# A change to a kernel

A Trainium2 kernel in raw Bass. Each change is traced through the code before it is run; then its result is given, and at the end why.

## The inputs

From the reference program:

~~~python
D_MODEL = 1024
BATCH = 1
SEQ = 256
DEPTH = 2
N_MIXERS = 4
ALPHA = (2 * DEPTH) ** 0.25
BETA = (8 * DEPTH) ** -0.25
LN_EPS = 1e-5
ML_HEADS = 4
ML_DV = D_MODEL // ML_HEADS
ML_DK = ML_DV // 2
ML_CHUNK = 64
ML_IN = 2 * ML_HEADS * ML_DK + 2 * D_MODEL + 4 * ML_HEADS
GLA_HEADS = 4
GLA_DK = D_MODEL // 2 // GLA_HEADS
GLA_DV = D_MODEL // GLA_HEADS
GLA_RANK = 16
GLA_TAU = 16.0
GLA_CHUNK = 32
GLA_IN = 2 * GLA_HEADS * GLA_DK + 2 * D_MODEL + 2 * GLA_RANK
LRU_WIDTH = D_MODEL
LRU_BLOCKS = 4
LRU_BW = LRU_WIDTH // LRU_BLOCKS
CONV_WIDTH = 4
LRU_C = 8.0
LRU_IN = 2 * LRU_WIDTH
MLA_HEADS = 8
MLA_NOPE = 128
MLA_ROPE = 64
MLA_DV = 128
MLA_Q_RANK = 384
MLA_KV_RANK = 256
MLA_IN = MLA_Q_RANK + MLA_KV_RANK + MLA_ROPE
ROPE_THETA = 10000.0
Q_BLOCK = 128
N_EXPERTS = 16
EXPERT_FF = 1024
CAPACITY_FACTOR = 2
N_MLSTM = (DEPTH - 0 + N_MIXERS - 1) // N_MIXERS
N_GLA = (DEPTH - 1 + N_MIXERS - 1) // N_MIXERS
N_LRU = (DEPTH - 2 + N_MIXERS - 1) // N_MIXERS
HEAD_DIM = 64
def setup_inputs(seed=0):
    out = dict(first_inputs(seed))
    for name, value in second_inputs(seed + 1).items():
        if name != "x":
            out[name + "_2"] = value
    for name, value in third_inputs(seed + 2).items():
        if name != "x":
            out[name + "_3"] = value
    return out
def setup_inputs(seed=0):
    import zlib
    import numpy as np
    out = dict(_drawn_inputs(seed))
    spreads = {}
    factors = {'mlstm_norm_g': 3.41,
     'gla_norm_g': 3.893,
     'l0_norm_g_2': 4.005,
     'l0_nsa_gate_b_2': 5.298,
     'l0_cmp_pe_k_2': 8.0,
     'mem_norm_g_2': 8.0,
     'pool_scale_3': 2.822,
     'c_w_in_3': 5.794,
     'c_w_out_3': 5.714,
     'rel_bias_3': 8.0,
     'final_norm_3': 2.789}
    for name, (base, spread) in spreads.items():
        noise = np.random.default_rng([zlib.crc32(name.encode()), seed]).standard_normal(out[name].shape)
        drawn = base * np.exp(spread * noise) if base else spread * noise
        out[name] = jnp.asarray(drawn.astype(out[name].dtype))
    for name, factor in factors.items():
        out[name] = (out[name] * factor).astype(out[name].dtype)
    return out
~~~

## The kernel

This version passes the check below. Parts that the changes do not touch are left out, as marked.

~~~python
import math
from contextlib import ExitStack, contextmanager
import numpy as np
import concourse.bass as bass
from concourse import mybir
F32 = mybir.dt.float32
F32R = mybir.dt.float32r
I32 = mybir.dt.int32
ALU = mybir.AluOpType
ACT = mybir.ActivationFunctionType
AX = mybir.AxisListType.X
P = 128
T = 256
TT = T // P
D = 1024
DC = D // P
BANK = 512
# ... lines 18 to 34 left out
E, CAP, FF = 16, 2 * T // 16, 1024
QUADS = E * CAP // P
EQ = P // CAP
# ... lines 38 to 42 left out
CONV_K = 31
# ... lines 44 to 96 left out
class Machine:
# ... lines 98 to 126 left out
        self.ps = ctx.enter_context(nc.psum_tensor("accumulators", [P, 8, BANK], F32))
# ... lines 128 to 131 left out
        self.block = None
# ... lines 133 to 155 left out
        self.router = self.small[:, 228:228 + DC * CAP].rearrange("p (c e) -> p c e", c=DC)
# ... lines 157 to 161 left out
        self.columns, self.column_start = {}, 488
# ... lines 163 to 166 left out
    def place(self, name, shape, dt=F32, offset=None):
        return self.nc.alloc_sbuf_tensor_at(name, shape, dt, offset=self.at[name] if offset is None else offset)
    def const(self, name, shape=None, rows=P):
        a, n = self.layout[name]
        v = self.cst[0:rows, a:a + n]
        return v
# ... lines 173 to 175 left out
        after = max(self.half_free[slot])
# ... lines 177 to 204 left out
        slot, after = 2 * pair, quarters(pair)
# ... lines 206 to 272 left out
        self.permuted = permuted
# ... lines 274 to 289 left out
    def stage(self, title, *names, joined=False):
        mine, other = self.sets[self.turn], self.sets[1 - self.turn]
        self.turn = 1 - self.turn
        assert len(names) <= SET
        self.stages += 1
        if not joined:
            self.close()
            self.block = self.region.enter_context(self.nc.Block(f"{title}_s{self.stages}", no_gpsimd_drain=True))
            self.xT_made = None
        else:
            self.entries += 4
        entries, before = self.entries, self.stages - 1
        @self.block.gpsimd
        def _(pool):
            if joined:
                pool.wait_ge(self.entered, entries)
            pool.sem_clear(range(other[0].num, other[-1].num + 1))
            pool.sem_inc(self.cleared, 1)
        if joined:
            @self.block.sync
            def _(sp):
                sp.wait_ge(self.cleared, before)
                sp.sem_inc(self.entered, 1)
            @self.block.tensor
            def _(pe):
                pe.wait_ge(self.cleared, before)
            @self.block.scalar
            def _(act):
                act.wait_ge(self.cleared, before)
                act.sem_inc(self.entered, 1)
            @self.block.vector
            def _(dve):
                dve.wait_ge(self.cleared, before)
                dve.sem_inc(self.entered, 1)
        yield self.block, {n: mine[i] for i, n in enumerate(names)}
# ... lines 325 to 335 left out
        self.n, self.stream, self.unit, self.start, self.size, self.buffer, self.after = n, stream, unit, start, size, buffer, after
# ... lines 337 to 370 left out
    def load(self, sp, u, part=None):
# ... lines 372 to 376 left out
        for place, src in self.parts[u][0::2 if u < self.shared else 1]:
            sp.dma_start(place(self.slot(u)), src).then_inc(self.m.slot_loaded[self.slots[u]], 16)
    def load_share(self, pool):
        for stream, u, after, _ in self.m.units:
# ... lines 381 to 400 left out
    def wait_loaded(self, eng, u):
        if u in self.extra:
            eng.wait_ge(self.m.extra_loaded[self.slots[u]], self.full[u])
        else:
            eng.wait_ge(self.m.slot_loaded[self.slots[u]], self.full[u])
            if u < self.shared:
                eng.wait_ge(self.m.share_loaded[u], 16 * len(self.parts[u][1::2]))
            if u in self.halved:
                eng.wait_ge(self.m.slot_loaded[self.slots[u] + 1], self.halved[u])
    def wait_used(self, eng, u):
        eng.wait_ge(self.m.used, self.end[u])
# ... lines 412 to 418 left out
    def __init__(self, m, w, columns, shared=0):
# ... lines 420 to 461 left out
    rows = wd.rearrange("(q e) (p c) n -> q c e p n", e=EQ, p=P)[QUADS - 1]
    ends = [[(lambda slot, k=k: slot[:, k * D:(k + 1) * D], rows[c, e + k]) for k in range(2)] for c in range(DC // 2, DC) for e in range(0, EQ, 2)]
    stream = Stream(m, units + ends, (), len(units), EXTRA)
# ... lines 465 to 474 left out
        last = pe.matmul(out, left[a], right[b], start=(start and i == 0), stop=(stop and i == 2), **kw)
# ... lines 476 to 483 left out
def bview(ap, axis, n):
    u = ap.unsqueeze(axis)
    shape = list(u.shape)
    shape[axis] = n
    return u.to_broadcast(shape)
class RmsTail:
# ... lines 490 to 492 left out
        self.sums = m.small[:, 0:8].rearrange("p (r t h) -> p r t h", r=2, t=TT)
        self.rstd = m.small[:, 8:12].rearrange("p (r t) -> p r t", r=2)
        self.warm = m.small[:, 12:13]
# ... lines 496 to 583 left out
    def vector(self, dve, s, acc, add, last):
# ... lines 585 to 602 left out
        def factor(r, t):
            mean(r, t)
            return root(r, t)
        def diagonal(f, t):
            dve.tensor_scalar(self.diagonal[t], self.m.const("ident"), f, None, ALU.mult).then_inc(s["diagonal_ready"], 1)
        def normed(t):
# ... lines 609 to 611 left out
            dve.scalar_tensor_tensor(x, x, f, self.gain_rows, ALU.mult, ALU.mult).then_inc(s["normed"], 1)
# ... lines 613 to 636 left out
            dve.scalar_tensor_tensor(x, x, f, self.gain_rows[:, BANK:2 * BANK], ALU.mult, ALU.mult).then_inc(s["normed"], 1)
# ... lines 638 to 657 left out
class LateTail(RmsTail):
# ... lines 659 to 661 left out
        self.factor, self.halved = m.small[:, 40:42], m.small[:, 42:44]
# ... lines 663 to 695 left out
    def spread(self, pe, spread):
# ... lines 697 to 740 left out
    def vector(self, dve, s, acc, add, last):
# ... lines 742 to 758 left out
        sums = self.sums
# ... lines 760 to 771 left out
                    dve.tensor_tensor(x, x, self.gain_rows[:, h * BANK:(h + 1) * BANK], ALU.mult).then_inc(s["normed"], 1)
# ... lines 773 to 782 left out
            dve.tensor_scalar(self.diagonal[t], self.m.const("ident"), self.factor[:, t:t + 1], None, ALU.mult).then_inc(s["diagonal_ready"], 1)
# ... lines 784 to 792 left out
class LnTail:
    def __init__(self, m, layer, i, norm, into, scratch=None, eps=1e-5, gain=None, amid=(), ahead=0):
        self.gain, self.amid, self.ahead = gain, dict(amid), ahead
        self.early_pieces = 2 if ahead else 1
        self.m, self.norm, self.into, self.scratch, self.eps = m, norm, into, scratch, eps
        self.g, self.b = (m.columns[f"{k}_{layer}{i}"] for k in ("ln_g", "ln_b"))
        self.stats = m.small[:, 0:24].rearrange("p (t h k) -> p t h k", t=TT, h=2)
        self.mv = m.small[:, 24:28].rearrange("p (t k) -> p t k", t=TT)
        self.rstd, self.shift, self.warm = m.small[:, 28:30], m.small[:, 30:32], m.small[:, 32:33]
# ... lines 802 to 820 left out
    def place(self, t, h):
        return self.m.ps[:, 2 * t + h, :]
# ... lines 823 to 827 left out
    def router_sums(self, pe, s):
        pe.wait_ge(s["router_reduced"], 2)
        pe.matmul(self.m.ps[:, 4, 0:2 * E], self.m.const("ones"), self.reduced, start=True, stop=True).then_inc(s["router_summed"], 1)
    def route(self, pe, s):
# ... lines 832 to 850 left out
        for t in range(TT):
            pe.wait_ge(s["parts_moved"], t + 1)
            pe.matmul(self.logit_sums(t), self.parts[:, t * P:(t + 1) * P], m.const("stack")[:, 0:E], start=True, stop=True).then_inc(s["logits"], 1)
# ... lines 854 to 860 left out
    def tensor(self, pe, s):
        m = self.m
        ident = m.const("ident")
# ... lines 864 to 866 left out
        for h in range(2):
            for t in range(TT):
# ... lines 869 to 872 left out
                for c in range(4 * h, 4 * h + 4):
                    last = pe.transpose(self.both(c)[:, t * P:(t + 1) * P], m.x[:, t, c * P:(c + 1) * P], ident)
# ... lines 875 to 881 stand in the diff
            act.wait_ge(s["var_ready"], t + 1)
            act.activation(self.rstd[:, t:t + 1], self.rstd[:, t:t + 1], ACT.Sqrt).then_inc(s["std_ready"], 1)
        def normed(t, h):
            act.wait_ge(s["shift_ready"], t + 1)
            act.activation(self.half(t, h), self.place(t, h), ACT.Identity, scale=self.rstd[:, t:t + 1],
                           bias=self.shift[:, t:t + 1]).then_inc(s["scalar_normed"], 1)
        if self.into == "router":
            root(0)
            for k, (t, c, n) in enumerate(((0, 0, 4), (0, 4, 4), (1, 0, 4), (1, 4, 2))):
                act.wait_ge(s["turned"], k + 1)
                self.move_rows(act.copy, t, c, n).then_inc(s["scalar_moved"], 1)
            for t in range(TT):
                act.wait_ge(s["parts"], t + 1)
                act.copy(self.parts[:, t * P:(t + 1) * P], m.ps[:, 2 * t, 0:P]).then_inc(s["parts_moved"], 1)
            root(1)
            act.activation(self.warm, m.const("ones")[:, 0:1], ACT.Exp).then_inc(s["warmed"], 1)
            act.wait_ge(s["warmed"], 2)
# ... lines 899 to 909 left out
        if self.into == "mixer":
            if self.gain is not None:
                act.wait_ge(s["gains_made"], 2)
# ... lines 913 to 924 left out
    def centre(self, dve, s):
        link, sums = self.link, self.m.ps[:, 4, 0:2 * E]
        dve.wait_ge(s["router_summed"], 1)
        link(dve.tensor_copy(self.offset, sums[:, E:2 * E]))
        dve.scalar_tensor_tensor(self.weights, bview(sums[:, 0:E], 1, DC), -1.0 / D, self.weights, ALU.mult, ALU.add).then_inc(s["router_centred"], 1)
# ... lines 930 to 942 left out
    def gains(self, dve, s):
        if self.gain is not None:
            for out, x in zip((self.g, self.b), self.plain):
                dve.tensor_tensor(out, x, self.gain, ALU.mult).then_inc(s["gains_made"], 1)
    def normed(self, dve, s, residual=None):
# ... lines 948 to 952 left out
        def stat(t, h):
            if self.into == "router":
# ... lines 955 to 961 stand in the diff
            dve.wait_ge(s["stats"], 2 * t + 2)
            aggregates(dve.bn_aggr(self.mv[:, t, :], self.stats[:, t, :, :]))
            dve.tensor_scalar(self.rstd[:, t:t + 1], self.mv[:, t, 1:2], self.eps, None, ALU.add).then_inc(s["var_ready"], 1)
        def factor(t):
            dve.wait_ge(s["std_ready"], t + 1)
            factors(dve.reciprocal(self.rstd[:, t:t + 1], self.rstd[:, t:t + 1]))
            dve.scalar_tensor_tensor(self.shift[:, t:t + 1], self.mv[:, t, 0:1], -1.0, self.rstd[:, t:t + 1], ALU.mult,
                                     ALU.mult).then_inc(s["shift_ready"], 1)
        if self.into == "router":
            piece(0, 0)
            stat(0, 0)
# ... lines 973 to 982 left out
            for t in range(TT):
                factor(t)
                dve.wait_ge(s["logits"], t + 1)
                dve.scalar_tensor_tensor(self.logits[:, t, :], self.logit_sums(t), self.rstd[:, t:t + 1], self.offset, ALU.mult,
                                         ALU.add).then_inc(s["combined"], 1)
            dve.wait_ge(s["shift_ready"], TT)
# ... lines 989 to 1000 stand in the diff
        def rest(c):
            return dve.tensor_tensor(m.xT_r[:, c, 1, :], self.scratch[:, c, :], m.xT_r[:, c, 0, :].bitcast(F32), ALU.subtract)
        if self.into == "mixer":
            m.xT_made = lambda pe, c: pe.wait_ge(s["vector_moved"], c + 1)
        if self.into == "mixer":
# ... lines 1006 to 1015 left out
class Out:
    def __init__(self, m, stream, chunks, lhs, tail, bank=0, hidden=None):
        self.m, self.stream, self.chunks, self.lhs, self.tail, self.bank, self.hidden = m, stream, chunks, lhs, tail, bank, hidden
        tail.bank = (bank + 4) % 8
    def place(self, t, h):
        return self.m.ps[:, self.bank + 2 * t + h, :]
# ... lines 1022 to 1025 left out
    def product(self, pe, i, t, h, last=False):
# ... lines 1027 to 1080 left out
    def scalar(self, act, s, warm=True):
# ... lines 1082 to 1090 left out
        self.m, self.stream, self.chunks, self.tail = m, stream, chunks, tail
# ... lines 1092 to 1145 left out
def mlstm(m, in_stream, out_stream, tail):
    GATES, Q, K, V, O = 0, 1, 2, 3, 5
    H, ar, w = ML_HEADS, m.arena, m.work
# ... lines 1149 to 1154 left out
    B, M, A, EM = (ar[0:H, a:a + 512].rearrange("p (d t) -> p d t", d=2) for a in (10272, 12320, 11296, 11808))
# ... lines 1156 to 1158 left out
    rows = w[0:H, 4096:4096 + 4 * T].rearrange("p (d k t) -> p d k t", d=2, k=2)
# ... lines 1160 to 1162 left out
    stats, mv, rstd = ([m.small[:, 64 + 18 * h + a:64 + 18 * h + a + n] for h in range(H)] for a, n in ((0, 12), (12, 4), (16, 2)))
    ident, ones = m.const("ident"), m.const("ones")
# ... lines 1165 to 1170 left out
    spread = m.ps[:, 5, :].rearrange("p (d t) -> p d t", d=2)
# ... lines 1172 to 1180 left out
    proj = Projection(m, in_stream, ("gates", "turned", "turned", "head_rows", "head_rows", "row_sigmoid", "row_sigmoid"),
                      {GATES: (G, gb), Q: q, K: keys, V: v_parts[0], V + 1: v_parts[1], O: o[0], O + 1: o[1]})
# ... lines 1183 to 1186 left out
    joined = JoinedOut(m, out_stream, DC, lambda c, t: [x[:, t * P:(t + 1) * P] for x in chunk(c)], tail)
    experts = stream_after(m, out_stream)
    tail.early = True
    with m.stage("mlstm", *proj.names, *joined.names, "exp_in", "exp_out", "gates_ready", "rows_turned", "m_ready", "em_ready", "back_turned",
# ... lines 1191 to 1208 left out
        def _(pe):
# ... lines 1210 to 1242 left out
            def sums(h, d):
# ... lines 1244 to 1492 left out
def moe(m, stream, layer, routed, tail, after_rows, under=None):
    ar = m.arena
    xin = ar[:, 0:4096].rearrange("p (q c n) -> p q c n", q=QUADS, c=DC)
    scatter = ar[:, 8192:9216].rearrange("p (q t) -> p q t", q=QUADS)
# ... lines 1497 to 1511 left out
    ident, ones = m.const("ident"), m.const("ones")
# ... lines 1513 to 1516 left out
    logits = routed.logits
    gate, up, down, turn = (bank_pair(k) for k in (0, 2, 4, 6))
    sums = (2, 6)
    STEP = EQ * DC // 4
# ... lines 1521 to 1528 left out
    tail.then = stream_after(m, stream)
    row_scratch = w[:, 4352:4352 + D]
    after_gains = tail.plain if tail.gain is not None else (tail.g, tail.b)
# ... lines 1532 to 1538 stand in the diff
            sp.wait_ge(m.used, stream.begin)
            stream.load_extra(sp, EXTRA[3])
            sp.wait_ge(s["max_ready"], 1)
            stream.load_extra(sp, EXTRA[1])
            for q in range(QUADS):
# ... lines 1544 to 1556 left out
        def _(pool):
            def diagonals(pool, place, column):
                blocks = place.rearrange("p (c n) -> p c n", c=DC)
                pool.tensor_tensor(blocks, bview(ident, 1, DC), bview(column, 2, P), ALU.mult).then_inc(s["rows_diagonal"], 1)
            stream.wait_used(pool, EXTRA[-1])
            diagonals(pool, row_scratch, routed.g)
            pool.wait_ge(s["rows_spread"], 1)
# ... lines 1564 to 1567 left out
                diagonals(pool, m.norm_rows[:, k, :], after_gains[k])
            if under:
# ... lines 1570 to 1575 stand in the diff
        @block.tensor
        def _(pe):
            def gather(c, place, at):
                for t in range(TT):
                    last = pe.matmul(place, m.x_permuted[:, t, c, :], sel[:, t].rearrange("p e j -> p (e j)")[:, at], start=(t == 0), stop=(t == TT - 1))
                return last
            def gather_first():
                pe.wait_ge(s["sel_ready"], 1)
                pe.wait_ge(s["permuted"], TT)
# ... lines 1585 to 1603 left out
            def scatter_turn():
                pe.wait_ge(s["selg_ready"], TT)
                for q in range(QUADS):
# ... lines 1607 to 1609 left out
                last.then_inc(s["scatter_turned"], 1)
            def summed(q):
# ... lines 1612 to 1624 stand in the diff
                    last = pe.matmul(row_bank[:, half * BANK:(half + 1) * BANK], ones, place[:, half * BANK:(half + 1) * BANK], start=True, stop=True)
                last.then_inc(s["rows_spread"], 1)
            def residual():
                if under:
# ... lines 1629 to 1634 left out
            def last_rows(j):
                for c in (j, j + 1):
# ... lines 1637 to 1641 left out
                    for half in range(2):
                        for e in range(EQ):
                            last = pe.matmul(down[e * CAP:(e + 1) * CAP, half * BANK:(half + 1) * BANK], hT[:, c, e * CAP:(e + 1) * CAP],
                                             stream.slot(first + e // 2)[:, e % 2 * D + half * BANK:e % 2 * D + (half + 1) * BANK],
# ... lines 1646 to 1651 stand in the diff
            last.then_inc(s["aff_turned"], 1)
            m.busy(pe, 2, 13)
# ... lines 1654 to 1659 left out
            for q in range(QUADS):
                for j in range(0, 3 * DC, 2):
                    if q == 0:
# ... lines 1663 to 1671 left out
                        if j == 20:
                            pe.wait_ge(s["rows_applied"], TT)
                            spread_rows(1, row_scratch)
                        if j == 22:
                            pe.wait_ge(s["rows_applied"], 2 * TT)
# ... lines 1677 to 1682 left out
                    if j == DC and q > 0:
                        pe.wait_ge(s["added"], 4 * q)
# ... lines 1685 to 1688 left out
                    if j == 2 * DC:
# ... lines 1690 to 1697 left out
                        pe.wait_ge(s["hT_ready"], q + 1)
# ... lines 1699 to 1726 left out
            pe.wait_ge(s["added"], 4 * QUADS - 4)
# ... lines 1728 to 1730 left out
        def _(act):
# ... lines 1732 to 1741 left out
            for t in range(TT):
                act.activation(m.x_permuted[:, t], m.x[:, t, :].rearrange("p (d c) -> p c d", c=DC), ACT.Identity, scale=routed.rstd[:, t:t + 1],
                               bias=routed.shift[:, t:t + 1]).then_inc(s["permuted"], 1)
            xin_first()
            for t in range(TT):
                act.activation(m.x[:, t, :], m.x[:, t, :], ACT.Identity, scale=routed.rstd[:, t:t + 1],
                               bias=routed.shift[:, t:t + 1]).then_inc(s["normed"], 1)
            for q in range(QUADS):
                stream.wait_used(act, STEP * (3 * q + 1) - 1)
                act.activation(sg, gate, ACT.Silu).then_inc(s["gate_done"], 1)
                if q in (1, 2):
                    act.wait_ge(s["rows_spread"], q + 2)
                    act.copy(m.norm_rows[:, q - 1, :], row_bank).then_inc(m.norm_made, 1)
                if under:
                    under.scalar(act, s, q)
                if q == 0:
                    xin_rest(0)
                    act.wait_ge(s["scatter_turned"], 1)
                    act.copy(scatter[:, 2:4].rearrange("p q t -> p (q t)"), m.ps[:, 7, :]).then_inc(s["scatter_moved"], 1)
                    xin_rest(1)
                if q == QUADS - 1:
# ... lines 1763 to 1769 stand in the diff
            tail.scalar(act, s)
            m.highs(act, stream_after(m, stream).piece(2))
        @block.vector
        def _(dve):
# ... lines 1774 to 1784 left out
            def answer(q, t, h):
                dve.wait_ge(s["summed"], 4 * q + 2 * t + h + 1)
# ... lines 1787 to 1790 left out
            def apply_row(k):
                dve.wait_ge(s["normed"], TT)
                dve.wait_ge(s["rows_spread"], k + 1)
                for t in range(TT):
                    if k == 1:
                        dve.wait_ge(s["rows_applied"], t + 1)
                    dve.tensor_tensor(m.x[:, t, :], m.x[:, t, :], row_bank, (ALU.mult, ALU.add)[k]).then_inc(s["rows_applied"], 1)
            tail.gains(dve, s)
            link(dve.tensor_reduce(rmax, logits, AX, ALU.max))
            dve.tensor_tensor(aff, logits, bview(rmax, 2, E), ALU.subtract).then_inc(s["max_ready"], 1)
# ... lines 1801 to 1803 left out
            dve.tensor_tensor(aff, aff, bview(rsum, 2, E), ALU.mult).then_inc(s["aff_ready"], 1)
# ... lines 1805 to 1839 left out
                dve.tensor_copy(hT.rearrange("p c n -> p (c n)"), turn).then_inc(s["hT_ready"], 1)
# ... lines 1841 to 1856 left out
                dve.tensor_copy(out[:, BANK:2 * BANK], down[:, BANK:2 * BANK]).then_inc(s["vector_half"], 1)
# ... lines 1858 to 1865 left out
def gla(m, in_stream, out_stream, tail):
    LOW, Q, K, V, Z = 0, 1, 2, 3, 5
    H, DK, DV, R = 4, P, 2 * P, GLA_RANK
    ar, w = m.arena, m.work
    q, keys = (ar[:, a:a + 1024].rearrange("p (h t) -> p h t", h=H) for a in (0, 1024))
    v, z = ([ar[:, a + 1024 * p:a + 1024 * p + 1024].rearrange("p (t n) -> p t n", t=TT) for p in range(2)] for a in (2048, 4096))
    B = [ar[:, 6144 + 512 * h:6656 + 512 * h].rearrange("p (d t) -> p d t", d=2) for h in range(H)]
# ... lines 1873 to 1881 left out
    stats, mv, rstd = ([m.small[:, 64 + 18 * h + a:64 + 18 * h + a + n] for h in range(H)] for a, n in ((0, 12), (12, 4), (16, 2)))
    ident, ones = m.const("ident"), m.const("ones")
# ... lines 1884 to 1896 left out
    proj = Projection(m, in_stream, ("low_rank", "turned", "turned", "plain", "plain", "row_silu", "row_silu"),
                      {LOW: lowT, Q: q, K: keys, V: v[0], V + 1: v[1], Z: z[0], Z + 1: z[1]})
# ... lines 1899 to 1906 left out
    joined = JoinedOut(m, out_stream, DC, lambda c, t: [x[:, t * P:(t + 1) * P] for x in chunk(c)], tail)
    experts = stream_after(m, out_stream)
    tail.early = True
    with m.stage("gla", *proj.names, *joined.names, "gate_w_scaled", "bias_ready", "gates_made", "sizes", "negatives", "exp_out", "ln_out", "steps", "sums_ready",
# ... lines 1911 to 2080 left out
        def _(dve):
# ... lines 2082 to 2090 left out
            def sums(h):
# ... lines 2092 to 2190 left out
class MemoryUnder:
# ... lines 2192 to 2196 left out
        self.m, self.a, self.rows, self.tiles = m, a, rows, tiles
# ... lines 2198 to 2298 left out
    def normed(self, dve, s):
# ... lines 2300 to 2337 left out
    def __init__(self, m, stream, kinds, places, cos=None, sin=None, tmp=None, half=(), late=None, homes=None):
        self.homes = homes or [2 * (u % 2) for u in range(len(kinds))]
        self.m, self.stream, self.kinds, self.places, self.late = m, stream, kinds, places, late
        self.cos, self.sin, self.tmp, self.half = cos, sin, tmp, half
# ... lines 2342 to 2356 left out
        m, stream = self.m, self.stream
# ... lines 2358 to 2364 left out
        m, stream, kind = self.m, self.stream, self.kinds[u]
# ... lines 2366 to 2441 left out
        rows = slice(0, HD) if (u, h) in self.half else slice(None)
# ... lines 2443 to 2494 left out
class TokenFactor:
# ... lines 2496 to 2499 left out
        self.factor, self.sums = m.small[:, 300:302], m.small[:, 302:306].rearrange("p (t h) -> p t h", t=TT)
# ... lines 2501 to 2515 left out
            dve.tensor_scalar(self.diagonal[t], self.m.const("ident"), self.factor[:, t:t + 1], None, ALU.mult).then_inc(s["row_diagonal"], 1)
    def spread(self, pe, s):
# ... lines 2518 to 2526 left out
    def __init__(self, q, k, v, rows, gate, high, low, causal=True, out=((6, 384), (7, 384)), own=None, compressed=None):
        self.q, self.k, self.v, self.rows, self.gate, self.high, self.low = q, k, v, rows, gate, high, low
# ... lines 2529 to 2537 left out
class Heads:
# ... lines 2539 to 2545 left out
        self.sums = [m.small[:, 24 * p + 6:24 * p + 12] for p in range(2)]
# ... lines 2547 to 2591 left out
    def exponentials(self, act, s, i):
        u, p = self.units[i], i % 2
        least, sums = self.least[p], self.sums[p]
# ... lines 2595 to 2614 left out
    def weigh(self, dve, s, i, link):
        u, p = self.units[i], i % 2
        sums = self.sums[p]
# ... lines 2618 to 2632 left out
        ident = m.const("ident")
# ... lines 2634 to 2654 left out
    def answer(self, pe, s, i):
# ... lines 2656 to 2658 left out
        joined = u.rows[0] == u.rows[1]
# ... lines 2660 to 2670 left out
        rows = self.out_rows(u)
# ... lines 2672 to 2684 left out
        rows = self.out_rows(u)
# ... lines 2686 to 2689 left out
        rows = self.out_rows(u)
# ... lines 2691 to 2698 left out
        rows = slice(k * HD, (k + 1) * HD)
# ... lines 2700 to 2708 left out
    ar, w = m.arena, m.work
# ... lines 2710 to 2716 left out
    proj = Projection(m, in_stream, ("swapped", "swapped", "late_plain", "late_silu", "swapped", "swapped", "late_plain", "late_silu", "late_half"), places,
                      cos=cos, sin=sin, tmp=m.cst[:, 512:1024].rearrange("p (i t) -> p i t", i=2), half=((NK, 0),), late=late, homes=(0, 2, 4, 0, 2, 0, 2, 0, 2))
# ... lines 2719 to 2987 left out
def odd_layer(m, in_stream, out_stream, a, kvm, cos, sin):
    H = RET_HEADS
# ... lines 2990 to 3004 left out
    stats = m.small[:, 48:72].rearrange("p (t k) -> p t k", t=TT)
# ... lines 3006 to 3019 left out
    with m.stage("odd", *proj.names, *heads.names, *("out_" + n for n in tail.names), "decay_loaded", "ret_scores", "decayed", "out_ready", "var_ready", "std_ready", "shift_ready",
# ... lines 3021 to 3103 left out
        def _(act):
            def normed(h):
# ... lines 3106 to 3209 left out
def ffn(m, gu_stream, down_stream, tail):
# ... lines 3211 to 3225 left out
    with m.stage("ffn", "silu_out", "gate_copied", "gate_summed", "up_copied", "up_summed", "hidden", "hidden_high", "hidden_low", "scaled", "spread", "spread_moved", "rows_normed", *tail.names, joined=True) as (block, s):
# ... lines 3227 to 3272 left out
        def _(act):
# ... lines 3274 to 3276 left out
            for u in range(n):
                m.highs(act, gs.piece(4 * u + 2 + LEAD))
                gs.wait_used(act, 2 * u)
                if u == 0:
                    act.wait_ge(s["spread"], 1)
# ... lines 3282 to 3284 left out
                act.copy(two(gate, u), sides(u, 0)[0]).then_inc(s["gate_copied"], 1)
# ... lines 3286 to 3293 left out
                act.copy(two(prod, u), sides(u, 1)[0]).then_inc(s["up_copied"], 1)
# ... lines 3295 to 3298 left out
        def _(dve):
# ... lines 3300 to 3302 left out
            for u in range(n):
# ... lines 3304 to 3309 left out
                dve.tensor_tensor(two(gate, u), two(gate, u), bview(late.rows_of, 1, 2), ALU.mult).then_inc(s["scaled"], 1)
# ... lines 3311 to 3320 left out
                dve.wait_ge(s["rows_normed"], TT)
            out.vector(dve, s, late.halved)
# ... lines 3323 to 3328 stand in the diff
    ar, w = m.arena, m.work
    gate, value = (ar[:, x:x + 1024].rearrange("p (c t) -> p c t", c=C) for x in (0, 1024))
    zp = ar[:, 2048:2048 + C * (T + 32)].rearrange("p (c t) -> p c t", c=C)
# ... lines 3332 to 3339 stand in the diff
    yT = ar[:, 6272:7296].rearrange("p (c t) -> p c t", c=C)
    halves = [[m.arena_r[:, x:x + 1024].rearrange("p (c t) -> p c t", c=C) for x in xs] for xs in ((0, 2048), (1024, 3200))]
    (pool_high, pool_low), (conv_high, conv_low) = halves
    late = m.late
    lv = [w[:, x:x + (C - max(k - 1, 0)) * (T + OFF)].rearrange("p (c t) -> p c t", t=T + OFF)
          for k, x in enumerate((0, 2304, 1088, 3392, 4352))]
    first_group = (0, 0, 1, 2, 3)
    dm = w[:, 4624:5648].rearrange("p (c t) -> p c t", c=C)
    scale, cb, lg, lb = (m.columns[k] for k in ("pool_scale", "conv_b", "conv_ln_g", "conv_ln_b"))
# ... lines 3349 to 3355 stand in the diff
        return m.ps[:, 6 + c // 2, c % 2 * T:c % 2 * T + T]
    proj = Projection(m, in_stream, ("scaled", "scaled", "scaled"), {GATE: gate, VALUE: value, POOLED: lv[0][:, :, OFF:]}, late.rows_of)
    def lhs(i, t):
# ... lines 3359 to 3365 stand in the diff
        own = {n: s["out_" + n] for n in tail.names}
        def shifted(engine, half, blocks, landed):
            groups = slice(2 * half, 2 * half + 2)
            for b in blocks:
                for k in range(S):
                    engine.dma_start(z4[32 * k:32 * k + 32, groups, b, :], zp[32 * b:32 * b + 32, groups, k:k + SHIFTED]).then_inc(landed, 16)
# ... lines 3372 to 3381 stand in the diff
            in_stream.fill(sp, in_stream.n)
            tail.sync(sp, own)
# ... lines 3384 to 3409 stand in the diff
                    for j in range(J):
                        for b in range(B):
                            last = pe.matmul(conv(c)[32 * b:32 * b + 32, :], taps[:, c, b, j, :], z4[:, c, b, S * j:S * j + T],
                                             start=(j == 0 and c % 2 == 0), stop=(j == J - 1), tile_position=(0, 32 * b), skip_group_check=True)
                last.then_inc(s["conv_done"], 1)
            def chunk(i):
                if i < C:
                    pe.wait_ge(s["pool_low"], i + 1)
                else:
                    pe.wait_ge(s["conv_low"], i - C + 1)
                out.chunk(pe, i)
            for u in range(3):
                for k in range(4):
                    proj.quarter(pe, s, u, k)
# ... lines 3424 to 3431 stand in the diff
            for g in range(C):
                last = pe.matmul(second(g), pw[:, g, :], dm[:, g, :], start=True, stop=True)
# ... lines 3434 to 3436 left out
            pe.wait_ge(s["biased"], C)
# ... lines 3438 to 3443 left out
            pe.wait_ge(s["normed"], 1)
            pe.wait_ge(s["pool_low"], C)
# ... lines 3446 to 3452 left out
            pe.wait_ge(s["conv_low"], C - 1)
            out.finish(pe, own["answered"], lambda: pe.wait_ge(s["conv_low"], C))
            tail.tensor(pe, own)
        @block.scalar
        def _(act):
            for u in range(3):
                for k in range(4):
                    proj.highs(act, u, k)
# ... lines 3461 to 3471 stand in the diff
            act.activation(rstd, m.const("ones")[:, 0:TT], ACT.Sqrt).then_inc(s["silu_warm"], 1)
            out.highs(act, 6)
            act.wait_ge(s["eps_added"], 1)
            act.activation(rstd, rstd, ACT.Sqrt).then_inc(s["std_ready"], 1)
            act.activation(m.small[:, 98:99], m.const("ones")[:, 0:1], ACT.Silu).then_inc(s["silu_warm"], 1)
            out.highs(act, DC)
            act.wait_ge(s["back_turned"], 1)
            for c in range(C):
                act.activation(yT[:, c, :], second(c), ACT.Silu, bias=lb[:, c:c + 1], scale=lg[:, c:c + 1]).then_inc(s["conv_out"], 1)
                act.wait_ge(s["conv_out"], c + 1)
                act.copy(conv_high[:, c, :], yT[:, c, :]).then_inc(s["conv_high"], 1)
            out.scalar(act, own)
        @block.vector
        def _(dve):
            link = chain(dve, s["steps"])
# ... lines 3487 to 3492 stand in the diff
                    if u > 0 and k == 0:
                        if u == 1:
                            late.moved(dve, s["spread"], s["spread_moved"])
                        proj.leave_vector(dve, s, u - 1, None)
                    if (u, k) == (2, 0):
                        dve.wait_ge(s["vector_freed"], proj.vector_count[VALUE])
                        dve.wait_ge(s["sig_out"], 1)
# ... lines 3500 to 3505 stand in the diff
                skip = first_group[k + 1] - first_group[k]
# ... lines 3507 to 3509 left out
            for g in range(C):
                sums = lv[g + 1][:, 0, OFF:]
                link(dve.tensor_tensor(dm[:, g, 0:16], sums[:, 0:16], first[:, g, :], ALU.mult))
# ... lines 3513 to 3523 left out
            dve.wait_ge(s["pool_high"], C)
            low(0)
            dve.wait_ge(s["last_shifted"], 16 * 2 * S)
            dve.wait_ge(s["last_shifted_too"], 16 * 2 * S)
# ... lines 3528 to 3533 left out
            added = [s["eps_added"], 0]
            dve.wait_ge(s["acc_turned"], 1)
            head_normed(dve, link, added, s["std_ready"], lambda t: m.ps[:, 4 + t, :], lambda t: tn[:, t, :], stats, mv, rstd, 1e-6)
            dve.sem_inc(s["normed"], 1)
# ... lines 3538 to 3543 left out
IDX_HEADS, IDX_DIM = 8, 64
# ... lines 3545 to 3582 left out
def selected_attention(m, in_stream, out_stream, tiles, tail):
    QI, INDEX, K, Q, V = 0, 1, (2, 5), (3, 6), (4, 7)
# ... lines 3585 to 3593 left out
    index = places[INDEX] = ar[0:IDX_DIM + IDX_HEADS, 11664:11920]
# ... lines 3595 to 3862 left out
def columns(a):
# ... lines 3864 to 3893 left out
def begin(m, x, gate_b):
# ... lines 3895 to 3897 left out
    def place(k, t, c):
        return m.xT_r[:, c:c + 2, k, t * P:(t + 1) * P]
# ... lines 3900 to 3944 left out
def layers(m, a, rows, tiles, out):
    q = iter(m.queue)
    under = MemoryUnder(m, a, rows, tiles)
# ... lines 3948 to 3968 left out
def kernel(**inputs):
# ... lines 3970 to 3984 left out
    tiles = nc.dram_tensor("bias_tiles", (HEADS, TT, P, T), F32, kind="Internal").ap()
# ... lines 3986 to 3988 left out
~~~

## The check

Each version is built for the chip and then run in the instruction-level simulator with its race detector on. The run must end, and the outputs must be finite and agree with the reference within bounds. A version can fail by a data race, a semaphore race, a deadlock, NaN or inf, wrong values, a read of memory that it has not written, or a refusal by the build. The simulator fills memory that was never written with NaN and refuses most reads of bytes that still belong to an earlier tile.

## Change 1, to the kernel above

~~~diff
--- before.py
+++ after.py
@@ -875,7 +875,9 @@
                     if c % 2 == 1 and t == 1:
                         last.then_inc(s["turned"], 1)
     def warm_root(self, act, s):
-        act.activation(self.warm, self.m.const("ones")[:, 0:1], ACT.Sqrt).then_inc(s["warmed"], 1)
+        warm = act.activation(self.warm, self.m.const("ones")[:, 0:1], ACT.Sqrt)
+        if self.into == "router":
+            warm.then_inc(s["warmed"], 1)
     def scalar(self, act, s):
         m = self.m
         def root(t):
@@ -955,7 +957,7 @@
                 dve.wait_ge(s["residual"], 2 * t + h + 1)
                 x = self.half(t, h)
             else:
-                dve.wait_ge(s["summed"], 4 * (QUADS - 1) + 2 * t + h + 1)
+                dve.wait_ge(s["summed"], 4 * (QUADS - 1) + 2 * h + t + 1)
                 x = self.place(t, h)
             dve.bn_stats(self.stats[:, t, h, :], x).then_inc(s["stats"], 1)
         def aggregate(t):
@@ -989,12 +991,12 @@
             dve.wait_ge(s["combined"], TT)
             return
         stat(0, 0)
+        stat(1, 0)
         stat(0, 1)
         aggregate(0)
-        stat(1, 0)
-        factor(0)
         stat(1, 1)
         aggregate(1)
+        factor(0)
         factor(1)
         dve.tensor_scalar(self.half(1, 0), self.place(1, 0), self.mv[:, 1, 0:1], self.rstd[:, 1:2], ALU.subtract,
                           ALU.mult).then_inc(s["vector_normed"], 1)
@@ -1532,7 +1534,7 @@
     row_bank = bank_pair(6)
     with m.stage("moe", "max_ready", "exp_ready", "steps", "aff_ready", "aff_turned", "pos_ready", "pos_turned", "sel_ready", "selg_ready",
                  "gathered", "xin_vector", "xin_scalar", "scatter_turned", "scatter_moved", "gate_done", "hidden_ready", "hidden_turned",
-                 "hT_ready", "scalar_half", "vector_half", "summed", "added", "rows_diagonal", "rows_spread", "rows_applied", *(n for n in tail.names[2:15] if n != "logits"), "gains_made", "warmed", "permuted", "normed", *(under.names if under else ()), joined=True) as (block, s):
+                 "hT_ready", "scalar_half", "vector_half", "summed", "added", "rows_diagonal", "rows_spread", "rows_applied", *(n for n in tail.names[2:15] if n != "logits"), "gains_made", "down_half", "permuted", "normed", *(under.names if under else ()), joined=True) as (block, s):
         @block.sync
         def _(sp):
             stream.fill(sp, 0)
@@ -1570,6 +1572,8 @@
                 pool.wait_ge(s["passed_on"], 1)
                 pool.wait_ge(s["tables_made"], 4)
                 pool.wait_ge(s["bias_lines"], 1)
+                for u in range(stream.n - DC, stream.n):
+                    stream.wait_loaded(pool, u)
                 stream_after(m, stream).load_share(pool)
                 pool.wait_ge(s["scalar_normed"], 3)
                 load_compressor(m, under.a, pool)
@@ -1612,13 +1616,19 @@
                 if q == 0:
                     pe.wait_ge(s["scatter_moved"], 2)
                     pe.wait_ge(s["rows_applied"], 2 * TT)
+                if q == QUADS - 1:
+                    for half in range(2):
+                        pe.wait_ge(s["scalar_half"] if half == 0 else s["vector_half"], q + 1)
+                        for t in range(TT):
+                            pe.matmul(tail.place(t, half), scatter[:, q, t * P:(t + 1) * P], out[:, half * BANK:(half + 1) * BANK],
+                                      start=False, stop=True).then_inc(s["summed"], 1)
+                    return
                 pe.wait_ge(s["scalar_half"], q + 1)
                 pe.wait_ge(s["vector_half"], q + 1)
                 for t in range(TT):
                     for half in range(2):
-                        place = m.ps[:, sums[t] + half, :] if q < QUADS - 1 else tail.place(t, half)
-                        pe.matmul(place, scatter[:, q, t * P:(t + 1) * P],
-                                  out[:, half * BANK:(half + 1) * BANK], start=q < QUADS - 1, stop=True).then_inc(s["summed"], 1)
+                        pe.matmul(m.ps[:, sums[t] + half, :], scatter[:, q, t * P:(t + 1) * P],
+                                  out[:, half * BANK:(half + 1) * BANK], start=True, stop=True).then_inc(s["summed"], 1)
             def spread_rows(k, place):
                 pe.wait_ge(s["rows_diagonal"], k + 1)
                 for half in range(2):
@@ -1646,6 +1656,8 @@
                                              start=False, stop=(c == DC - 1), tile_position=(0, e * CAP))
                             if half == 1 and e % 2 == 1:
                                 last.then_inc(m.used, 1)
+                        if half == 0 and c == DC - 1:
+                            last.then_inc(s["down_half"], 1)
             pe.wait_ge(s["aff_ready"], 1)
             for t in range(TT):
                 last = pe.transpose(m.ps[0:E, 1, t * P:(t + 1) * P], aff[:, t, :], ident)
@@ -1763,7 +1775,10 @@
                     tail.warm_root(act, s)
                     if tail.ahead:
                         m.highs(act, tail.then.piece(1))
-                stream.wait_used(act, STEP * (3 * q + 3) - 1 if q < QUADS - 1 else stream.n - 1)
+                if q < QUADS - 1:
+                    stream.wait_used(act, STEP * (3 * q + 3) - 1)
+                else:
+                    act.wait_ge(s["down_half"], 1)
                 if q > 0:
                     act.wait_ge(s["summed"], 4 * q)
                 act.copy(out[:, 0:BANK], down[:, 0:BANK]).then_inc(s["scalar_half"], 1)
@@ -3323,6 +3338,7 @@
 def pool_conv(m, in_stream, out_stream, a, tail):
     C, B, S, J = 4, 4, 4, 8
     GATE, VALUE, POOLED = 0, 1, 2
+    TAPS = ((1, 2), (1, 3), (2, 1), (2, 2))
     PAD = CONV_K - 1
     OFF = 16
     SHIFTED = T + S * (J - 1)
@@ -3332,8 +3348,7 @@
     z4 = ar[:, 3200:3200 + C * B * SHIFTED].rearrange("p (c b t) -> p c b t", c=C, b=B)
     taps = ar[:, 7744:11840].rearrange("p (c b j n) -> p c b j n", c=C, b=B, j=J)
     pw = ar[:, 11840:12352].rearrange("p (c d) -> p c d", c=C)
-    cw_rows = ar[0:CONV_K, 3200:5248].rearrange("p (i s n) -> p i s n", i=C * B, s=S)
-    cw_loaded = ar[0:CONV_K, 5248:5760].rearrange("p (i n) -> p i n", n=32)
+    cw_loaded = ar[0:CONV_K, 5248:5760]
     cw = m.small[:, 100:100 + C * B * J].rearrange("p (i j) -> p i j", i=C * B)
     acc = ar[:, 4224:5248].rearrange("p (c t) -> p c t", c=C)
     tn = ar[:, 5248:6272].rearrange("p (t n) -> p t n", t=TT)
@@ -3349,7 +3364,7 @@
     stats, mv, rstd = m.small[:, 80:92], m.small[:, 92:96], m.small[:, 96:98]
     ident = m.const("ident")
     first = m.const("pool_count").rearrange("p (g t) -> p g t", g=C)
-    rows_of_taps = m.ps[:, 7, :].rearrange("p (i k) -> p i k", i=C * B)
+    columns_of_taps = m.ps[:, 7, 0:C * 32].rearrange("p (c k) -> p c k", c=C)
     def conv(c):
         return m.ps[:, 4 + c // 2, c % 2 * T:c % 2 * T + T]
     def second(c):
@@ -3359,7 +3374,7 @@
         high, low = halves[i // C]
         return [x[:, i % C, t * P:(t + 1) * P] for x in (high, low)]
     out = Out(m, out_stream, DC, lhs, tail)
-    with m.stage("pool_conv", *proj.names, *("out_" + n for n in tail.names), "spread", "spread_moved", "pool_w_loaded", "conv_w_loaded", "cw_copied", "cw_spread",
+    with m.stage("pool_conv", *proj.names, *("out_" + n for n in tail.names), "spread", "spread_moved", "pool_w_loaded", "conv_w_loaded", "cw_turned",
                  "cw_moved", "taps_made", "zeroed", "sig_out", "gated", "first_shifted", "last_shifted", "first_shifted_too", "last_shifted_too", "conv_done", "biased", "means_ready", "pooled",
                  "pool_high", "pool_low", "acc_turned", "eps_added", "std_ready", "normed", "back_turned", "conv_out", "conv_high", "conv_low",
                  "silu_warm", "steps", joined=True) as (block, s):
@@ -3372,10 +3387,10 @@
         @block.sync
         def _(sp):
             sp.wait_ge(m.used, in_stream.begin)
-            sp.dma_start(cw_loaded, a["conv_w_3"][0].rearrange("k (i n) -> k i n", n=32)).then_inc(s["conv_w_loaded"], 16)
+            sp.dma_start(cw_loaded, a["conv_w_3"][0]).then_inc(s["conv_w_loaded"], 16)
             sp.dma_start(pw, a["pool_w_3"][0].rearrange("g c d -> c g d")).then_inc(s["pool_w_loaded"], 16)
             in_stream.fill(sp, 4)
-            sp.wait_ge(s["cw_spread"], 1)
+            sp.wait_ge(s["cw_turned"], 1)
             for half in range(2):
                 sp.wait_ge(s["gated"], half + 1)
                 shifted(sp, half, (0, 1), s["first_shifted"] if half == 0 else s["last_shifted"])
@@ -3384,26 +3399,22 @@
             out_stream.fill(sp, out_stream.n)
         @block.gpsimd
         def _(pool):
-            pool.wait_ge(s["conv_w_loaded"], 16)
-            pool.tensor_copy(cw_rows, bview(cw_loaded, 2, S)).then_inc(s["cw_copied"], 1)
             pool.memset(zp[:, :, 0:PAD], 0.0).then_inc(s["zeroed"], 1)
             pool.memset(zp[:, :, PAD + T:], 0.0).then_inc(s["zeroed"], 1)
             for k in range(5):
                 pool.memset(lv[k][:, :, 0:OFF], 0.0).then_inc(s["zeroed"], 1)
-            pool.wait_ge(s["cw_moved"], S)
-            pool.tensor_tensor(taps.rearrange("p c b j n -> p (c b j) n"), bview(m.const("stack"), 1, C * B * J),
-                               bview(cw.rearrange("p i j -> p (i j)"), 2, 32), ALU.mult).then_inc(s["taps_made"], 1)
             for half in range(2):
                 pool.wait_ge(s["gated"], half + 1)
                 shifted(pool, half, (2, 3), s["first_shifted_too"] if half == 0 else s["last_shifted_too"])
         @block.tensor
         def _(pe):
-            def spread_taps():
-                pe.wait_ge(s["cw_copied"], 1)
-                for i in range(C * B):
-                    last = pe.matmul(rows_of_taps[:, i, :], cw_rows[:, i].rearrange("p s n -> p (s n)"), ident[0:CONV_K, 0:32], start=True, stop=True)
-                last.then_inc(s["cw_spread"], 1)
+            def turn_taps():
+                pe.wait_ge(s["conv_w_loaded"], 16)
+                for c in range(C):
+                    last = pe.matmul(columns_of_taps[:, c, :], cw_loaded[:, c * P:(c + 1) * P], ident[0:CONV_K, 0:32], start=True, stop=True)
+                last.then_inc(s["cw_turned"], 1)
             def convolve(half):
+                pe.wait_ge(s["taps_made"], 2 * half + 2)
                 pe.wait_ge(s["first_shifted"] if half == 0 else s["last_shifted"], 16 * 2 * S)
                 pe.wait_ge(s["first_shifted_too"] if half == 0 else s["last_shifted_too"], 16 * 2 * S)
                 for c in (2 * half, 2 * half + 1):
@@ -3424,8 +3435,7 @@
                     if (u, k) == (0, 3):
                         late.spread(pe, s["spread"])
                     if (u, k) == (1, 0):
-                        spread_taps()
-            pe.wait_ge(s["taps_made"], 1)
+                        turn_taps()
             convolve(0)
             pe.wait_ge(s["means_ready"], 1)
             pe.wait_ge(s["pool_w_loaded"], 16)
@@ -3461,11 +3471,6 @@
                     if (u, k) == (1, 1):
                         act.wait_ge(s["vector_freed"], proj.vector_count[GATE])
                         act.activation(gate, gate, ACT.Sigmoid).then_inc(s["sig_out"], 1)
-                    if (u, k) == (1, 2):
-                        act.wait_ge(s["cw_spread"], 1)
-                        for i in range(S):
-                            rows = slice(32 * i, 32 * i + 32)
-                            act.copy(cw[rows], rows_of_taps[rows].rearrange("p i (j s) -> p i j s", s=S)[:, :, :, i]).then_inc(s["cw_moved"], 1)
             act.wait_ge(s["pooled"], 1)
             for c in range(C):
                 act.activation(pool_high[:, c, :], second(c), ACT.Copy, scale=scale[:, c:c + 1]).then_inc(s["pool_high"], 1)
@@ -3487,6 +3492,18 @@
             def gated(half):
                 groups = slice(2 * half, 2 * half + 2)
                 dve.tensor_tensor(zp[:, groups, PAD:PAD + T], value[:, groups, :], gate[:, groups, :], ALU.mult).then_inc(s["gated"], 1)
+            def tap_columns():
+                dve.wait_ge(s["cw_turned"], 1)
+                of_block = cw.rearrange("p (c b) j -> p c b j", c=C)
+                for b in range(B):
+                    rows = columns_of_taps[32 * b:32 * b + 32].rearrange("p c (j k) -> p c j k", k=S)
+                    for k in range(S):
+                        dve.tensor_copy(of_block[32 * k:32 * k + 32, :, b, :], rows[:, :, :, k]).then_inc(s["cw_moved"], 1)
+            def make_taps(c):
+                dve.wait_ge(s["cw_moved"], B * S)
+                columns = cw[:, c * B:(c + 1) * B, :].rearrange("p b j -> p (b j)")
+                dve.tensor_tensor(taps[:, c].rearrange("p b j n -> p (b j) n"), bview(m.const("stack"), 1, B * J), bview(columns, 2, 32),
+                                  ALU.mult).then_inc(s["taps_made"], 1)
             for u in range(3):
                 for k in range(4):
                     proj.lows(dve, u, k)
@@ -3500,6 +3517,10 @@
                         dve.wait_ge(s["zeroed"], 7)
                         gated(0)
                         gated(1)
+                    if (u, k) == (1, 1):
+                        tap_columns()
+                    if (u, k) in TAPS:
+                        make_taps(TAPS.index((u, k)))
             proj.leave_vector(dve, s, POOLED, None)
             dve.wait_ge(s["vector_freed"], proj.vector_count[POOLED])
             for k in range(4):
~~~

### Trace

1. The diff in order:
- `warm_root`: increments `warmed` only for the router tail.
- `stat`: the `summed` threshold becomes 12 + 2h + t + 1.
- mixer part of `LnTail.normed`: order of `stat`, `aggregate`, `factor` changes (`self.stats`, `self.mv`, sems `stats`, `var_ready`, `shift_ready`).
- moe names: `warmed` replaced by `down_half`.
- moe pool: waits for the last DC stream units to be loaded.
- `summed(q)`: the last quad goes half by half (banks of `tail.place`, sem `summed`).
- `last_rows`: new `down_half` increment.
- moe scalar: the last quad waits for `down_half`.
- pool_conv: tap weights turned by 4 matmuls into bank 7, columns 0:128. The moves and the taps product shift to the vector engine (`cw_turned`, `cw_moved`, `taps_made`, `TAPS`).

2. `warmed`. The router path has `act.wait_ge(s["warmed"], 2)`, met by the root warm-up and the Exp. Both still increment when `into == "router"`. The moe tail reaches the mixer part of `normed`, where `warm_root` no longer looks up the name. The printed moe lines have no other use.

3. `summed` thresholds. QUADS = 16*32/128 = 4, so quads 0 to 2 give 12. Quad 3 then issues (t0,h0), (t1,h0), (t0,h1), (t1,h1), values 13, 14, 15, 16. The new formula gives stat(0,0) 13, stat(1,0) 14, stat(0,1) 15, stat(1,1) 16. `place(t, h)` is bank 2t+h, so bank 0 is read while PE goes on in bank 2, then 1, then 3. Each read follows the last write of its own bank. `answer` uses 4q+2t+h+1, whose order for q below 3 is unchanged.

4. `down_half`. In `last_rows`, c runs to DC-1 = 7. After the half-0 loop over e at c = 7, `last` is the e = 3 matmul. It carries no `m.used` increment, since that needs half == 1. The Trainium skill's tensor engine page says matmuls complete in program order, so all of half 0 of `down` (bank 4) has landed. PE then writes half 1 in bank 5 while ACT reads bank 4. ACT's write of `out[:, 0:BANK]` also waits for `summed` 12, the end of quad 2's reads. This closes.

5. Quad 3 of `summed(q)`. Half 0 waits `scalar_half` 4, half 1 waits `vector_half` 4. Neither copy needs `summed` beyond 12 in the printed lines, so no cycle appears. `start=False` onto the tail banks is kept from before.

6. The mixer order in `LnTail.normed`. Before: stat(0,0), stat(0,1), aggregate(0), stat(1,0), factor(0), stat(1,1), aggregate(1), factor(1). After: stat(0,0), stat(1,0), stat(0,1), aggregate(0), stat(1,1), aggregate(1), factor(0), factor(1). Does each aggregate wait for its own statistics? The writer is `dve.bn_stats(self.stats[:, t, h, :], x).then_inc(s["stats"], 1)`. The reader is `dve.wait_ge(s["stats"], 2 * t + 2)` followed by `bn_aggr(self.mv[:, t, :], self.stats[:, t, :, :])`.
Values by hand: stat(0,0) gives 1, writing stats[:,0,0]. stat(1,0) gives 2, writing stats[:,1,0]. stat(0,1) gives 3, writing stats[:,0,1]. aggregate(0) waits for 2 and reads stats[:,0,0] and stats[:,0,1].
The value 2 is already met when stat(1,0) completes, so the writer of stats[:,0,1] need not have finished. In the old order 2 meant (0,0) and (0,1), exactly its inputs.

7. Does anything else order stat(0,1) before aggregate(0)? They are neighbours on the vector queue. stat(0,1) waits for `summed` 15, which orders its own input and not its output. The `aggregates(...)` wrapper takes the already issued `bn_aggr`, so it can only affect what follows. The Trainium skill's vector engine page states that the DRAIN does not make a same-engine read after write safe, and names a semaphore as a remedy. The kernel itself waits on such values on the same engine, as with `steps` links and this `stats` wait. The 6-word statistics block of (0,1) is thus read with no completion wait, on every schedule of the moe tails.

8. aggregate(1) waits for 4, met only after stat(1,1), so its inputs are complete. factor(0) and factor(1) wait for `std_ready` 1 and 2. ACT's root(t) waits for `var_ready` t+1, both issued earlier, so no cycle forms.

9. Pool's new `wait_loaded` on the last 8 stream units. Which fills they depend on stands mostly in left-out lines; the printed part shows no wait of those loads on the later pool work.

10. pool_conv operands. `cw_loaded` is [31, 512], and each matmul contracts 31 rows into 128 partitions and 32 columns. Column 31 of `ident[0:31, 0:32]` is zero, so tap 31 is written as zero rather than left unwritten. The four outputs take 128 fp32 columns of bank 7. `tap_columns` moves rows 32b.. with tap 4j+k to partitions 32k.., block (c, b), column j. This is the old layout, where partition group s took tap 4j+s. There are 16 moves, matching B*S = 16.

11. pool_conv ordering. PE turns the taps after quarter (1,0), DVE moves them at (1,1). make_taps runs at (1,2), (1,3), (2,1), (2,2), counts 1 to 4. `convolve(0)` waits for 2 and `convolve(1)` for 4, matching c pairs (0,1) and (2,3). Bank 7 is rewritten by conv only after `taps_made`, hence after the bank-7 reads. The z4 DMAs overwrite `cw_loaded` (5248:5760): sync waits for `cw_turned`. Pool waits for `gated`, issued by DVE at (2,0) after its own `cw_turned` wait. The operands of the taps product are all SBUF with full partitions, so that closes.

12. Ranking. The certain fault is step 6: `stats` >= 2 lets bn_aggr read stats[:,0,1] while its bn_stats may be in flight. All increments come from one queue in order, so the failure is unordered memory access and not a semaphore ambiguity. The moe stage precedes any checked output. The forecast is a data race on `self.stats` between stat(0,1) and aggregate(0).

Verdict before the run: it fails with a data race (chance of passing: 6 in 100).

### Result

The version failed with a data race.

~~~text
RaceCondition: Single-core race (core 0)
READ(small_61) without proper synchronization with prior op WRITE(small_61) which is DVE instruction #243, but this READ is only synchronized with DVE instructions through #242.
Prior Instruction I-3110 : DVE BNStats wait:S[set0_20]>=15 out=[dt.float32@small_61_set+6:[[768, 128], [1, 6]]] in=[dt.float32@accumulators_set+512:[[4096, 128], [1, 512]]]  update:S[set0_25]++1
Current Instruction I-3112 : DVE BNStatsAggregate wait:S[set0_25]>=2 out=[dt.float32@small_61_set+24:[[768, 128], [1, 2]]] in=[dt.float32@small_61_set:[[768, 128], [1, 12]]]  update:S[set0_26]++1
~~~

## Trying a fix

Step 6 found it: `small` +6, six words, is `stats[:, 0, 1]`, whose BNStats (DVE #243) is third in the new order, while the BNStatsAggregate waits for 2. Outside the router, `aggregate(t)` needs `t + 3`; the router keeps `2 * t + 2`.

~~~diff
--- before.py
+++ after.py
@@ -962,5 +962,5 @@
             dve.bn_stats(self.stats[:, t, h, :], x).then_inc(s["stats"], 1)
         def aggregate(t):
-            dve.wait_ge(s["stats"], 2 * t + 2)
+            dve.wait_ge(s["stats"], 2 * t + 2 if self.into == "router" else t + 3)
             aggregates(dve.bn_aggr(self.mv[:, t, :], self.stats[:, t, :, :]))
             dve.tensor_scalar(self.rstd[:, t:t + 1], self.mv[:, t, 1:2], self.eps, None, ALU.add).then_inc(s["var_ready"], 1)
~~~

Count 3 is reached only when stat(0,0), stat(1,0) and stat(0,1) have completed, and count 4 adds stat(1,1); both increments are issued before their waits, so no deadlock arises. The interleaved order stays. The remaining risk is a fault hidden behind this one, in the last quad's half order, the pool's new load wait or the taps in `pool_conv`; the printed counts there agree, but several of their neighbours are left out. Chance of passing: 85 in 100.

The patched version passed the check.

The run confirms the new thresholds in the simulator; the patched version was not run on a chip. The patch cures the fault: 3 is the first count that covers both blocks `aggregate(0)` reads, and the wait of `aggregate(1)` stays 4. Nothing of the change is given up. The router's order of `stat` calls is partly left out, and its wait is unchanged. The untouched hunks passed together, none tested alone.

## Why change 1 failed

The deciding rule is in the Trainium skill's VectorE page: the DRAIN does not make a same-engine read after write safe. Queue order therefore does not protect the read, and a chip may aggregate stale statistics. Before the change `stat(0, 0)` and `stat(0, 1)` ran first, so the old threshold covered both inputs. This exact `bn_stats`/`bn_aggr` pair on a chip was not run.

The trace in hindsight. The forecast was right; steps 6 and 7 decided it.

Step 11 is false where it says "Bank 7 is rewritten by conv". `conv(c)` uses banks 4 and 5; bank 7 is rewritten by `second(g)` for g = 2 and 3. Those matmuls follow `convolve(0)`, whose wait for `taps_made` 2 comes after all 16 `cw_moved` moves, so the reads are still covered.

Step 9 rested on left-out lines, and step 12's placing of the moe stage before any checked output is a guess. The patched version keeps the `down_half`, half-by-half `summed`, pool wait and tap changes, and its pass shows no fault in them in the simulator; it does not test the order of the stages.

To carry over. When instructions that raise one shared count are reordered, recount which of them brings the semaphore to each threshold and check that every block a waiting reader reads is among those completed, even when writers and reader share the VectorE queue.
